# A change to a kernel

A Trainium2 kernel in raw Bass. Each change is traced through the code before it is run; then its result is given, and at the end why.

## The inputs

From the reference program:

~~~python
D_MODEL = 1024
BATCH = 1
SEQ = 256
DEPTH = 1
HEAD_DIM_A = 64
N_HEADS_A = 8
WIDTH_A = N_HEADS_A * HEAD_DIM_A
DILATED_BRANCHES = ((128, 1), (512, 4), (2048, 16))
N_HEADS_B = 8
QK_NOPE_DIM = 64
QK_ROPE_DIM = 32
V_HEAD_DIM = 64
QK_HEAD_DIM_B = QK_NOPE_DIM + QK_ROPE_DIM
Q_LORA_RANK = 768
KV_LORA_RANK = 256
WIDTH_B = N_HEADS_B * V_HEAD_DIM
ROPE_THETA = 10000.0
MIX_WIDTH = WIDTH_A + WIDTH_B
D_FF = 4 * D_MODEL
REL_BUCKETS = 32
REL_MAX_DIST = 2048
Q_BLOCK = 128
EPS = 1e-6
IN_SPLITS = (WIDTH_A, WIDTH_A, WIDTH_A, Q_LORA_RANK, KV_LORA_RANK, QK_ROPE_DIM)
IN_WIDTH = sum(IN_SPLITS)
DEPTH_2 = 2
PLE_DIM = 256
N_HEADS = 16
HEAD_DIM = 64
ATT_DIM = N_HEADS * HEAD_DIM
NSA_KV_HEADS = 4
NSA_KV_DIM = NSA_KV_HEADS * HEAD_DIM
CMP_BLOCK = 32
CMP_STRIDE = 16
CMP_HIDDEN = 256
SEL_BLOCK = 64
SEL_TOPN = 16
WINDOW = 512
NSA_Q_BLOCK = 64
NSA_PROJ = ATT_DIM + 6 * NSA_KV_DIM + 3 * N_HEADS
MOBA_KV_HEADS = 4
MOBA_KV_DIM = MOBA_KV_HEADS * HEAD_DIM
MOBA_BLOCK = 256
def setup_inputs(seed=0):
    out = dict(first_inputs(seed))
    for name, value in second_inputs(seed + 1).items():
        if name != "x":
            out[name + "_2"] = value
    return out
def setup_inputs(seed=0):
    import zlib
    import numpy as np
    out = dict(_drawn_inputs(seed))
    spreads = {}
    factors = {'qnorm_a_g': 4.199,
     'knorm_a_g': 4.011,
     'cq_norm_g': 5.852,
     'ckv_norm_g': 3.437,
     'qnorm_b_g': 3.586,
     'knorm_b_g': 3.232,
     'ln_ple_2': 5.016,
     'a_q_norm_2': 6.274,
     'a_k_norm_2': 4.851,
     'a_ck_pos_2': 7.173,
     'kv_norm_2': 3.31,
     'k_norm_shared_2': 5.31,
     'b_q_norm_2': 5.324,
     'moe_b_group_2': 6.15,
     'moe_b_expert_2': 3.996}
    for name, (base, spread) in spreads.items():
        noise = np.random.default_rng([zlib.crc32(name.encode()), seed]).standard_normal(out[name].shape)
        drawn = base * np.exp(spread * noise) if base else spread * noise
        out[name] = jnp.asarray(drawn.astype(out[name].dtype))
    for name, factor in factors.items():
        out[name] = (out[name] * factor).astype(out[name].dtype)
    return out
~~~

## The kernel

This version passes the check below. Parts that the changes do not touch are left out, as marked.

~~~python
import math
import numpy as np
TOKENS, TILES, P = 256, 2, 128
D_MODEL, KB = 1024, 8
HEADS_A, DIM_A = 8, 64
Q_RANK, KV_RANK, NOPE, ROPE = 768, 256, 64, 32
DIM_B = NOPE + ROPE
IN_WIDTH = 3 * HEADS_A * DIM_A + Q_RANK + KV_RANK + ROPE
NSA_WIDTH = 1024 + 6 * 256 + 48
HEADS, KV_HEADS, DIM = 16, 4, 64
N_CMP, CMP_PAD = 15, 16
EXPERTS, GROUPS, PER_GROUP = 32, 4, 8
# ... lines 13 to 15 left out
SLOTS, SLOT, PAIRS = 8, 1024, 4
# ... lines 17 to 19 left out
TABLE = {}
# ... lines 21 to 27 left out
ROUTE = {}
_at = 0
for _name, _width in (("place", SORTED), ("before", 128), ("ones", 128), ("first", 64), ("bounds", 64), ("expert", 32),
# ... lines 31 to 34 left out
def route_table():
    t = np.zeros((P, ROUTE_WIDTH), np.float32)
    def put(name, value, rows=P):
        at, width = ROUTE[name]
        t[:rows, at:at + width] = value
    q, e = np.arange(P)[:, None], np.arange(EXPERTS)
    put("place", np.arange(SORTED)[None])
    put("before", q < np.arange(P)[None])
# ... lines 43 to 63 left out
def constant_table():
    t = np.zeros((P, TABLE_WIDTH), np.float32)
    def put(name, value, rows=P):
        at, width = TABLE[name]
        t[:rows, at:at + width] = value.reshape(rows, width)
# ... lines 69 to 82 left out
    group, block = np.arange(KV_HEADS * CMP_PAD) // CMP_PAD, np.arange(KV_HEADS * CMP_PAD) % CMP_PAD
    put("spread", (block[:, None] == np.arange(P)[None] % CMP_PAD) & (group[:, None] % 2 == np.arange(P)[None] // 64),
# ... lines 85 to 97 left out
def build_program(nc, a, out):
# ... lines 99 to 109 left out
    bank = ctx.enter_context(nc.psum_tensor("bank", [P, 8, 512], F32))
    region = -(-nc.sbuf_base // 32) * 32
    ring = sb("ring", [P, SLOTS * SLOT + PAIRS * 2 * SLOT])
# ... lines 113 to 121 left out
    x_high = sb("x_high", [P, KB, TOKENS], F32R)
# ... lines 123 to 132 left out
    weight_parts = nc.alloc_sbuf_tensor_at("weight_parts", [P, PAIRS, 2, SLOT], F32R,
# ... lines 134 to 136 left out
    x_low = nc.alloc_sbuf_tensor_at("x_low", [P, KB, TOKENS], F32R, offset=work_at + 4096)
# ... lines 138 to 145 left out
    HIGH, LOW = 0, 1
    value_banks = bank[:, 6:8, :].rearrange("p t (h x d) -> p t h x d", h=4, x=2)
    def const(name, n=P):
        at, width = TABLE[name]
        return table[0:n, at:at + width]
# ... lines 151 to 231 left out
    counts = sb("counts", [EXPERTS, P])
# ... lines 233 to 258 left out
    turned, act_turned, dve_turned = sem("turned"), sem("act_turned"), sem("dve_turned")
    lin_made, act_took, dve_took = sem("lin_made"), sem("act_took"), sem("dve_took")
# ... lines 261 to 308 left out
    splits = []
    unit_at = []
    unit_waits = []
    def chunk(view_of, src, n_places, user):
# ... lines 313 to 316 left out
        for q in places:
            if last_user[q] is not None and last_user[q] not in waits:
                waits.append(last_user[q])
            last_user[q] = user
        uses[at] += 1
        view = view_of(ring[:, at * SLOT:(at + n_places) * SLOT])
        chunks.append(dict(view=view, src=src, waits=waits, landed=(landed[at], 16 * uses[at])))
        return chunks[-1]
    def units():
        stage = len(unit_at)
        unit_at.append(len(chunks))
        per = UNIT // SLOT
        waits = [[u for u in last_user[per * q:per * (q + 1)] if u] for q in range(RAW)]
        waits[RAW - 1].append((lin_made, splits[-1]["made"]))
        unit_waits.append(waits)
        for q in range(SLOTS):
            last_user[q] = (down_split, OPEN + UNITS * (stage + 1))
        next_place[0] = 0
    def expert_units():
        layer = len(unit_at) - 1
        unit_at.append(len(chunks))
        per = UNIT // SLOT
        waits = [[u for u in last_user[per * q:per * (q + 1)] if u] for q in range(DEPTH)]
        for q in range(2, DEPTH):
            waits[q].append((lin_made, splits[-1]["made"]))
        unit_waits.append(waits)
        for q in range(SLOTS):
            last_user[q] = (ex_down, BLOCKS * layer + BLOCKS - DEPTH + q // per + 1)
        next_place[0] = 0
    def stage_done(stage):
        return (down_made, OPEN + UNITS) if stage == 1 else (ex_down, BLOCKS * (stage - 1))
    lins = []
    made = [0]
    took = {"act": 0, "dve": 0}
    def took_sem(engine):
        return act_took if engine == "act" else dve_took
    def linear(w, k, n_cols, operand, dest, kind, norm=None, norm_part=0, at=0, halved_end=False):
        jobs = []
        wide = [512] * (n_cols // 512)
        if n_cols % 512:
            rest = n_cols % 512 + (wide.pop() if n_cols % 512 < 256 else 0)
            wide += [rest] if rest <= 512 else [rest // 2, rest - rest // 2]
        if halved_end:
            wide += [256, wide.pop() - 256]
        c0 = at
        for width in wide:
            group = []
            for t in range(TILES):
                engine = "dve" if kind == "add" or (kind == "copy" and t == 1) else "act"
                took[engine] += 1
                group.append(dict(m=len(lins), width=width, t=t, operand=operand, dest=dest[:, t, c0:c0 + width],
                                  kind=kind, engine=engine, took=took[engine],
                                  scale=norm and norm["parts"][norm_part][3]["scale"][:, t:t + 1],
                                  rooted=norm and norm["rooted"] + norm_part + 1))
                lins.append(group[-1])
            numbers = []
            for kp in range(0, k, 2):
                number = len(splits)
                c = chunk(lambda x: x[:, 0:2 * width].rearrange("p (k n) -> p k n", k=2),
                          w.rearrange("(p k) n -> p k n", k=k)[:, kp:kp + 2, c0:c0 + width], 1,
                          (weights_split, number + 1))
                splits.append(dict(chunk=c, width=width, made=made[0] + TILES, stage=len(unit_at)))
                numbers.append(number)
                for t, job in enumerate(group):
                    job["made"] = made[0] + t + 1
                made[0] += TILES
            for job in group:
                job["splits"] = numbers
            jobs += group
            c0 += width
        return run(jobs)
    def run(jobs):
        for job in jobs:
            job["end"] = jobs[-1]["splits"][-1]
        return jobs
    turns = []
    turn_took = {"act": 0, "dve": 0}
    def turn(source, k, dests):
        jobs = []
        view = source.rearrange("p t (c k) -> p t k c", k=k)
# ... lines 397 to 406 stand in the diff
        counts = {}
        for engine in ("act", "dve"):
            turn_took[engine] += 1
            counts[engine] = turn_took[engine]
        turns.append(dict(m=len(turns), j=0, view=view, dests=[(dest, gain)], keys=True, counts=counts))
        return turns[-1:]
    def turn_pairs(view, dest, gain):
        jobs = []
        for j in range(0, 4, 2):
            counts = {}
            for engine in ("act", "dve"):
                turn_took[engine] += 1
                counts[engine] = turn_took[engine]
            jobs.append(dict(m=len(turns), j=j, view=view, dests=[(dest, gain)], pairs=True, counts=counts))
            turns.append(jobs[-1])
        return jobs
    def turn_heads(view, n, dest, gain):
        d = dest.shape[0]
        jobs = []
        for j in range(0, n, 2):
            engine = ("act", "dve")[len(turns) % 2]
            turn_took[engine] += 1
            jobs.append(dict(m=len(turns), j=j, view=view, dests=[(dest, gain)], heads=d,
                             counts={engine: turn_took[engine]}))
            turns.append(jobs[-1])
        return jobs
    roots = []
    stat_at = [0]
    def root(n, dim, n_part=P):
        w = stat_at[0]
        stat_at[0] += 6 * n
        v = [stat[0:n_part, w + i * n:w + (i + 1) * n] for i in range(6)]
        roots.append(dict(m=len(roots), sum=v[0], root=v[1], mean=v[2], tmp=v[3], first=v[4], scale=v[5], dim=dim))
        return roots[-1]
    def heads(view, n, d):
        return view.rearrange("p t (h d) -> p t h d", d=d)
    def scales(r, lo, n):
        return r["scale"].rearrange("p (t h) -> p t h", t=TILES)[:, :, lo:lo + n]
    norms = []
    def norm(sources):
        n = dict(m=len(norms), parts=[(s, d, w, root(TILES, w)) for s, d, w in sources],
                 sums=sum(len(x["parts"]) for x in norms) * TILES,
                 rooted=sum(len(x["parts"]) for x in norms))
        norms.append(n)
        return n
    n_mix = norm([(h, rows, D_MODEL)])
    t_mix = turn(h, KB, [(x_high, gains["norm_mix_g"], x_low)])
    x_parts = (x_high, x_low)
    l_lat = linear(a["w_in"], KB, Q_RANK + KV_RANK + ROPE, x_parts, proj, "copy", n_mix, at=1536)
    l_qa = linear(a["w_in"], KB, 512, x_parts, proj, "copy", n_mix, at=0)
    l_ka = linear(a["w_in"], KB, 512, x_parts, proj, "copy", n_mix, at=512)
    n_lat = norm([(proj[:, :, 1536:2304], rows[:, :, 0:Q_RANK], Q_RANK),
                  (proj[:, :, 2304:2560], rows[:, :, Q_RANK:Q_RANK + KV_RANK], KV_RANK)])
    t_cq = turn(proj[:, :, 1536:2304], 6, [(cq_high, gain_cq, cq_low)])
    t_ckv = turn(proj[:, :, 2304:2560], 2, [(ckv_high, gain_ckv, ckv_low)])
    l_uq = linear(a["w_uq"], 6, Q_RANK, (cq_high, cq_low), qb, "copy", n_lat, 0)
    l_ukv = linear(a["w_ukv"], 2, 1024, (ckv_high, ckv_low), kvb, "copy", n_lat, 1)
    l_va = linear(a["w_in"], KB, 512, x_parts, proj, "copy", n_mix, at=1024)
    run(l_lat + l_qa + l_ka + l_uq + l_ukv + l_va)
    r_a = root(32, DIM_A)
    r_bq = root(16, DIM_B)
    r_bk = root(16, DIM_B)
    qa, ka, vb_q, vb_k = (heads(x, 8, d) for x, d in ((proj[:, :, 0:512], 64), (proj[:, :, 512:1024], 64), (qb, 96),
                                                      (kb, 96)))
    qaT, kaT, qbT, kbT = turned_heads(0, 4, P), turned_pairs(8), turned_heads(16, 8, 96), turned_heads(24, 8, 96)
    t_a = (turn_heads(heads(proj[:, :, 0:512], 4, P), 4, qaT, head_gain[:, 0:1]) +
           turn_pairs(heads(proj[:, :, 512:1024], 4, P), kaT, head_gain[:, 1:2]))
    t_b = [job for i in range(0, 8, 2) for view, dest in ((vb_q, qbT), (vb_k, kbT))
           for job in turn_heads(view[:, :, i:i + 2], 2, dest[:, i:i + 2], None)]
    t_mix1 = turn(mix, KB, [(x_high, None, x_low)])
    l_o = linear(a["w_o"], KB, D_MODEL, x_parts, h, "add")
    n_ffn = norm([(h, rows, D_MODEL)])
    t_ffn = turn(h, KB, [(x_high, gains["norm_ffn_g"], x_low)])
    units()
    n_nsa = norm([(h, rows, D_MODEL)])
    t_nsa = turn(h, KB, [(x_high, gains["ln_mix0"], x_low)])
# ... lines 483 to 493 left out
    cmp_chunks.append(load_compressor(1))
# ... lines 495 to 504 left out
    t_mix2 = turn(mix, KB, [(x_high, None, x_low)])
# ... lines 506 to 508 left out
    def moe_and_ple(layer):
# ... lines 510 to 514 left out
        t_ple[layer] = turn(h, KB, [(x_high, gains[f"ln_ple{layer}"], x_low)])
# ... lines 516 to 519 left out
    t_moba = turn(h, KB, [(x_high, gains["ln_mix1"], x_low)])
# ... lines 521 to 534 left out
    t_mix3 = turn(mix, KB, [(x_high, None, x_low)])
# ... lines 536 to 539 left out
    def attention(cores):
        s = dict(first=n_heads[0], cores=cores, heads=[x for c in cores for x in c["heads"]])
        n_heads[0] += len(s["heads"])
        return s
    def core(heads_here, at, gate=None, add=False):
        return dict(heads=heads_here, at=at, gate=gate, add=add)
    att_a = attention([core([dict(q=qaT[:, h_ // 2], k=kaT[:, h_ % 2, h_ // 2], v=(proj, 1024 + 64 * h_), bias="toep", head=h_)
                             for h_ in range(c, c + 4)], c) for c in (0, 4)])
    att_b = attention([core([dict(q=qbT[:, h_], k=kbT[:, h_], v=(kvb, 64 + 128 * h_), bias="causal", head=h_)
                             for h_ in range(c, c + 4)], 8 + c) for c in (0, 4)])
    att_n = attention([core([dict(q=nqT[:, 2 * g + r // 2], k=kT[:, r % 2, g // 2, g % 2], v=(proj, v_at + 64 * g), bias="alibi",
                                  head=4 * g + r) for r in range(4)], 4 * g, gate, gate == 2)
                       for g in range(KV_HEADS) for kT, v_at, gate in ((nksT, 1792, 1), (nkwT, 2304, 2))])
    att_m = attention([core([dict(q=mqT[:, 2 * g + r // 2], k=mkT[:, r % 2, g // 2, g % 2],
# ... lines 554 to 556 left out
    def load_small(dest, src):
        small.append((dest, src))
# ... lines 559 to 565 left out
    for i, src in enumerate((a["qnorm_a_g"], a["knorm_a_g"], a["a_q_norm_2"][0], a["a_k_norm_2"][0, 0],
# ... lines 567 to 572 left out
    for i, (pos, w2) in enumerate((("a_ck_pos_2", "a_ck_w2_2"), ("a_cv_pos_2", "a_cv_w2_2"))):
# ... lines 574 to 580 left out
        load_small(embed[:, i], a["p_2"][i, 0].rearrange("(t p) n -> p t n", p=P))
    load_small(rel[:, :], a["rel_bias"])
    load_small(routes[:, :], a["routes"])
    load_small(pos_i[:, :], a["positions"][0].rearrange("(t p) -> p t", p=P))
    def wait_small(eng):
        eng.wait_ge(small_loaded, 16 * len(small))
    def wait_table(eng):
        eng.wait_ge(table_loaded, 16)
    def act_norm(act, n):
        for i, (src, dest, width, r) in enumerate(n["parts"]):
            for t in range(TILES):
                nc.scalar.activation(dest[:, t, :], src[:, t, :], ACT.Square,
                                     accum_out=r["sum"][:, t:t + 1]).then_inc(squares_summed, 1)
            act.wait_ge(squares_summed, n["sums"] + TILES * (i + 1))
            act_root(act, r)
    def act_norm_squares(act, n):
        (src, dest, width, r), = n["parts"]
        for t in range(TILES):
            nc.scalar.activation(dest[:, t, :], src[:, t, :], ACT.Square,
                                 accum_out=r["sum"][:, t:t + 1]).then_inc(squares_summed, 1)
        act.wait_ge(squares_summed, n["sums"] + TILES)
    def act_root(act, r):
        nc.scalar.activation(r["root"], r["sum"], ACT.Sqrt, scale=1.0 / r["dim"],
                             bias=eps[0:r["sum"].shape[0], 0:1]).then_inc(roots_taken, 1)
    dve_steps = [0]
    def dve_link(dve, ins):
        dve_steps[0] += 1
        ins.then_inc(dve_step, 1)
        dve.wait_ge(dve_step, dve_steps[0])
    def dve_root(dve, r, signal=None):
        dve.wait_ge(roots_taken, r["m"] + 1)
        dve_link(dve, nc.vector.reciprocal(r["first"], r["root"]))
        dve_link(dve, nc.vector.tensor_scalar(r["mean"], r["sum"], 1.0 / r["dim"], EPS, ALU.mult, ALU.add))
        dve_link(dve, nc.vector.tensor_tensor(r["tmp"], r["first"], r["first"], ALU.mult))
        dve_link(dve, nc.vector.tensor_tensor(r["mean"], r["tmp"], r["mean"], ALU.mult))
        dve_link(dve, nc.vector.tensor_scalar(r["tmp"], r["mean"], -0.5, 1.5, ALU.mult, ALU.add))
        last = nc.vector.tensor_tensor(r["scale"], r["first"], r["tmp"], ALU.mult)
        if signal is None:
            dve_link(dve, last)
        else:
            last.then_inc(signal, 1)
    def dve_norm(dve, n):
        for i, (src, dest, _, r) in enumerate(n["parts"]):
            dve_root(dve, r, rooted)
    def wait_turn_bank(pe, j):
        if j["m"] >= 4:
            before = turns[j["m"] - 4]["counts"]
            if "act" in before:
                pe.wait_ge(act_turned, before["act"])
            if "dve" in before:
                pe.wait_ge(dve_turned, before["dve"])
    def pe_turn_tiles(pe, jobs, ready):
        for t in range(TILES):
            pe.wait_ge(*ready[t])
            for j in jobs:
                if t == 0:
                    wait_turn_bank(pe, j)
                for kk in range(2):
                    mm = nc.tensor.transpose(bank[:, 4 + j["m"] % 4, kk * 256 + t * P:kk * 256 + (t + 1) * P],
                                             j["view"][:, t, j["j"] + kk, :], ident)
                if t == TILES - 1:
                    mm.then_inc(turned, 1)
    def pe_turn(pe, jobs):
        for j in jobs:
            wait_turn_bank(pe, j)
            b = 4 + j["m"] % 4
            for kk in range(2):
                for t in range(TILES):
                    mm = nc.tensor.transpose(bank[0:j.get("heads", P), b, kk * 256 + t * P:kk * 256 + (t + 1) * P],
                                             j["view"][:, t, j["j"] + kk, :], ident)
            mm.then_inc(turned, 1)
    def take_turn(eng, jobs, engine):
        for j in jobs:
            if engine not in j["counts"]:
                continue
# ... lines 656 to 661 stand in the diff
                (dest, gain), = j["dests"]
                half, other = (0, 1) if engine == "act" else (1, 0)
                pairs = bank[:, b, :].rearrange("p (g n) -> p g n", g=2)
                for at in (half, other):
                    src = pairs[64 * half:64 * half + 64]
                    to = dest[64 * at:64 * at + 64, at, :, half, :]
                    scale = gain[64 * half:64 * half + 64]
                    last = (nc.scalar.activation(to, src, ACT.Copy, scale=scale) if engine == "act" else
                            nc.vector.tensor_scalar(to, src, scale, None, ALU.mult))
                last.then_inc(act_turned if engine == "act" else dve_turned, 1)
                continue
            if "pairs" in j:
                (dest, gain), = j["dests"]
                half = 0 if engine == "act" else 1
                src = bank[64 * half:64 * half + 64, b, :]
                to = dest[64 * half:64 * half + 64, half, j["j"]:j["j"] + 2, :].rearrange("p c n -> p (c n)")
                scale = gain[64 * half:64 * half + 64]
                last = (nc.scalar.activation(to, src, ACT.Copy, scale=scale) if engine == "act" else
                        nc.vector.tensor_scalar(to, src, scale, None, ALU.mult))
                last.then_inc(act_turned if engine == "act" else dve_turned, 1)
                continue
            if "heads" in j:
                d = j["heads"]
                (dest, gain), = j["dests"]
                src, to = bank[0:d, b, :], dest[:, j["j"]:j["j"] + 2, :].rearrange("p h n -> p (h n)")
                if engine == "act":
                    last = nc.scalar.copy(to, src) if gain is None else nc.scalar.activation(to, src, ACT.Copy,
                                                                                             scale=gain)
                else:
                    last = (nc.vector.tensor_copy(to, src) if gain is None else
                            nc.vector.tensor_scalar(to, src, gain, None, ALU.mult))
                last.then_inc(act_turned if engine == "act" else dve_turned, 1)
                continue
            for d in j["dests"]:
                dest, gain = d[0], d[1]
                if gain is None:
                    src = bank[:, b, :].rearrange("p (k n) -> p k n", k=2)
                    to = dest[:, j["j"]:j["j"] + 2, :]
                    if engine == "act":
                        last = nc.scalar.copy(to, src)
                    elif split:
                        last = nc.vector.tensor_tensor(d[2][:, j["j"]:j["j"] + 2, :], src, to, ALU.subtract)
                    else:
                        last = nc.vector.tensor_copy(to, src)
                    continue
                for kk in range(2):
                    k = j["j"] + kk
                    src = bank[:, b, kk * 256:kk * 256 + 256]
                    if engine == "act":
                        last = nc.scalar.activation(dest[:, k, :], src, ACT.Copy, scale=gain[:, k:k + 1])
                    elif split:
                        last = nc.vector.scalar_tensor_tensor(out=d[2][:, k, :], in0=src, scalar=gain[:, k:k + 1],
# ... lines 714 to 733 stand in the diff
                        pe.wait_ge(took_sem(before["engine"]), before["took"])
                    n = j["width"]
                    at = (j["t"] * P, (j["t"] + 1) * P)
                    for kk in range(2):
                        for i, (x, w) in enumerate(((HIGH, HIGH), (HIGH, LOW), (LOW, HIGH))):
                            mm = nc.tensor.matmul(bank[:, j["m"] % 4, 0:n], j["operand"][x][:, 2 * c + kk, at[0]:at[1]],
                                                  weight_parts[:, number % PAIRS, w, kk * n:(kk + 1) * n],
# ... lines 741 to 746 stand in the diff
        raw_weights = x["chunk"]["view"].rearrange("p k n -> p (k n)")
        high, low = (weight_parts[:, number % PAIRS, w, 0:n] for w in (HIGH, LOW))
        if engine == "act":
            eng.wait_ge(*x["chunk"]["landed"])
            if number >= PAIRS:
                eng.wait_ge(lin_made, splits[number - PAIRS]["made"])
            if x["stage"] and (number < PAIRS or splits[number - PAIRS]["stage"] < x["stage"]):
                eng.wait_ge(*stage_done(x["stage"]))
            nc.scalar.copy(high, raw_weights).then_inc(weights_high, 1)
        else:
            eng.wait_ge(weights_high, number + 1)
            nc.vector.tensor_tensor(low, raw_weights, high, ALU.subtract).then_inc(weights_split, 1)
    def split_first(eng, jobs, engine, lo=0, hi=PAIRS):
        first = jobs[0]["splits"][0]
        for number in range(first + lo, min(first + hi, jobs[0]["end"] + 1)):
            split(eng, number, engine)
    def take_linear(eng, jobs, engine, between=None):
        for group in zip(jobs[0::2], jobs[1::2]):
            for c, number in enumerate(group[0]["splits"]):
                if between is not None and group[0] is jobs[0] and c in between:
                    between[c]()
                if number + PAIRS <= group[0]["end"]:
                    split(eng, number + PAIRS, engine)
            for j in group:
                if j["engine"] != engine:
                    continue
                eng.wait_ge(lin_made, j["made"])
                if j["rooted"]:
                    eng.wait_ge(rooted, j["rooted"])
                src = bank[:, j["m"] % 4, 0:j["width"]]
                if j["kind"] == "add":
                    nc.vector.tensor_tensor(j["dest"], j["dest"], src, ALU.add).then_inc(dve_took, 1)
                elif j["kind"] == "gate":
                    nc.scalar.activation(j["dest"], src, ACT.Sigmoid, scale=j["scale"]).then_inc(act_took, 1)
                elif j["rooted"] and engine == "act":
                    nc.scalar.activation(j["dest"], src, ACT.Copy, scale=j["scale"]).then_inc(act_took, 1)
                elif j["rooted"]:
                    nc.vector.tensor_scalar(j["dest"], src, j["scale"], None, ALU.mult).then_inc(dve_took, 1)
                elif engine == "act":
                    nc.scalar.copy(j["dest"], src).then_inc(act_took, 1)
                else:
                    nc.vector.tensor_copy(j["dest"], src).then_inc(dve_took, 1)
    def took_at(job):
        return took_sem(job["engine"]), job["took"]
    def wait_took(eng, jobs):
        for engine in ("act", "dve"):
            n = max((j["took"] for j in jobs if j["engine"] == engine), default=0)
            if n:
                eng.wait_ge(took_sem(engine), n)
    def scale_heads(engine, view, scale, signal):
        n, d = view.shape[2], view.shape[3]
        for t in range(TILES):
            last = engine.tensor_tensor(view[:, t], view[:, t], scale[:, t].unsqueeze(2).to_broadcast([P, n, d]),
                                        ALU.mult)
        last.then_inc(signal, 1)
    def probT_of(n):
        return (act_probT, dve_probT)[n % 2], n // 2 + 1
    def scores_of_pair(pe, n, pair):
        for lo, hi, keys in ((0, P, P), (P, 2 * P, 2 * P)):
            for i, x in enumerate(pair):
                rows_here = slice(64 * i, 64 * i + 64)
                at = 0 if lo == 0 else P
                mm = nc.tensor.matmul(bank[:, (n + i) % 4, at:at + keys], x["q"][rows_here, lo:hi],
                                      x["k"][rows_here, 0:keys], start=True, stop=True)
                if lo:
                    mm.then_inc(scores_made, 1)
    def scores_of_four(pe, n, four):
        for pair in (0, 2):
            if n >= 4:
                pe.wait_ge(biased, n + pair - 2)
            scores_of_pair(pe, n + pair, four[pair:pair + 2])
    def pe_attention(pe, s, compressed=False, by_four=False, between=None, before_values=None, scored=2, free=None, turned_by=None):
        def scores(n, x):
            if n >= 4:
# ... lines 821 to 842 left out
        if not by_four:
            for j in range(len(here) + 3):
                if j < len(here):
                    if j % 2 == 0:
                        wait_turned(pe, turned_by[j:j + 2])
# ... lines 848 to 853 left out
        if free is not None:
# ... lines 855 to 858 left out
        if free is None:
# ... lines 860 to 863 left out
        if between is not None:
# ... lines 865 to 867 left out
        if before_values is not None:
# ... lines 869 to 889 left out
    def exps_of(act, n):
# ... lines 891 to 893 left out
        for t, (lo, hi) in enumerate(((0, P), (P, SPAN))):
# ... lines 895 to 899 left out
    def act_attention(act, s, compressed=False, by_four=False, begun=0, later=None):
# ... lines 901 to 906 left out
        for j in range(count + 1):
# ... lines 908 to 911 left out
            if j == 2 and later is not None:
# ... lines 913 to 918 left out
    def bias_head(dve, n, x):
# ... lines 920 to 929 left out
        for t, (lo, hi) in enumerate(((0, P), (P, SPAN))):
# ... lines 931 to 934 left out
    def dve_attention(dve, s, compressed=False, by_four=False, begun=0, later=None):
# ... lines 936 to 944 left out
        def mix_core(number, c):
            dve.wait_ge(probs_made, 4 * (number + 1))
            link(nc.vector.reciprocal(share[:, :], total[:, number % 2, :]))
            share4 = share[:, :].rearrange("p (t h) -> p t h", t=TILES)
            if c["gate"] is not None:
# ... lines 950 to 952 left out
            dve.wait_ge(values_made, 4 * (number + 1))
            to = part[:, :, :].rearrange("p (t h) d -> p t h d", t=TILES) if c["add"] else here
            nc.vector.tensor_tensor(to, value_banks[:, :, :, 1, :], shares, ALU.mult).then_inc(mixed, 1)
            dve.wait_ge(mixed, number + 1)
# ... lines 957 to 959 left out
        if by_four:
            for j in range(len(here) + 4):
# ... lines 962 to 966 left out
                if j == 4 and later is not None:
# ... lines 968 to 1055 left out
            dve.wait_ge(c_values, x + 1)
            here = mix[:, x % 2, 512 * (x // 2):512 * (x // 2) + 512]
            nc.vector.tensor_tensor(here, here, bank[:, (x + 1) % 4, :], ALU.add).then_inc(c_taken, 1)
    def pe_clear(pe, n):
        for q in range(4):
            mm = nc.tensor.matmul(bank[:, q, :], zeros[0:32, 0:P], zeros[0:32, :], start=True, stop=False,
                                  skip_group_check=True)
        mm.then_inc(acc_cleared, 1)
    def unit_slot(u):
        return u % RAW, u // RAW + 1
    def in_landed_at(u):
        return 16 * unit_slot(u)[1]
    def down_landed_at(u):
        return 16 * unit_slot(u)[1]
    def sp_units(sp):
        w_in = a["w_ff1"].rearrange("(p k) (u n) -> p u k n", k=KB, n=P)
        w_down = a["w_ff2"].rearrange("(u p) n -> p u n", p=P)
        def load_in(at, u):
            sp.dma_start(raw[:, at, 0:1024].rearrange("p (k n) -> p k n", k=KB), w_in[:, u]).then_inc(in_landed[at], 16)
        def load_down(at, u):
            sp.dma_start(raw[:, at, 2048:3072], w_down[:, u, :]).then_inc(down_landed[at], 16)
        def free_slot(at):
            for wait in unit_waits[0][at]:
                sp.wait_ge(*wait)
        for at in range(RAW):
            free_slot(at)
            load_in(at, at)
            if at < RAW - 1:
                load_down(at, at)
        with sp.Fori(0, 9) as i:
            for u in range(RAW):
                sp.wait_ge(in_split, u + 1 + i * RAW)
                load_in(u, i * RAW + (u + RAW))
                sp.wait_ge(down_split, OPEN + u + i * RAW)
                load_down((u + 2) % RAW, i * RAW + (u + 2))
        for u in (27, 28):
            sp.wait_ge(in_split, u + 1)
            load_in(u % RAW, u + RAW)
            sp.wait_ge(down_split, OPEN + u)
            load_down((u + 2) % RAW, u + 2)
        sp.wait_ge(down_split, OPEN + 29)
        load_down(31 % RAW, 31)
    def up_at(layer, b):
        slot = b % DEPTH
        return up_landed[slot], 32 * (layer * (BLOCKS // DEPTH) + b // DEPTH + 1)
    def low_at(layer, b):
        slot = b % DEPTH
        return low_landed[slot], 16 * (layer * (BLOCKS // DEPTH) + b // DEPTH + 1)
    def sp_experts(sp, layer):
        gate, up = (a[w][layer].rearrange("e (p k) f -> p e k f", k=KB) for w in ("moe_w_gate_2", "moe_w_up_2"))
        low = a["moe_w_down_2"][layer].rearrange("e p n -> p e n")
        first = BLOCKS * layer
        for b in range(BLOCKS):
            slot = b % DEPTH
            if b < EXPERTS:
                at = b
            else:
                sp.wait_ge(steps_ready, layer + 1)
                at = sp.value_load(steps_i[0:1, b:b + 1], min_val=0, max_val=EXPERTS - 1)
            if b < DEPTH:
                for wait in unit_waits[layer + 1][slot]:
                    sp.wait_ge(*wait)
            else:
                sp.wait_ge(ex_up, first + b - DEPTH + 1)
            for q, w in enumerate((gate, up)):
                sp.dma_start(expert_w[:, slot, q * 1024:(q + 1) * 1024].rearrange("p (k n) -> p k n", k=KB).unsqueeze(1),
                             w[:, ds(at, 1)]).then_inc(up_landed[slot], 16)
            if b >= DEPTH:
                sp.wait_ge(ex_down, first + b - DEPTH + 1)
            sp.dma_start(expert_w[:, slot, 2048:3072].unsqueeze(1), low[:, ds(at, 1)]).then_inc(low_landed[slot], 16)
    BODY, ROUNDS = 6, 5
    def pe_in(pe, u, i=0, turned_by=()):
        b = 4 + u % 2
        pe.wait_ge(in_split, u + 1 + i * BODY)
        if u >= 2:
            pe.wait_ge(hid_scaled, u - 1 + i * BODY)
        for k in range(KB):
            if turned_by and k % 2 == 0:
                wait_turned(pe, turned_by[k // 2:k // 2 + 1])
            for n, (w, x) in enumerate(((HIGH, x_high), (HIGH, x_low), (LOW, x_high))):
                mm = nc.tensor.matmul(bank[:, b, 0:256], parts[:, u % 2, w, k * P:(k + 1) * P], x[:, k, :],
                                      start=k == 0 and n == 0, stop=k == KB - 1 and n == 2)
        mm.then_inc(hid_made, 1)
    def pe_down(pe, u, i=0):
        pe.wait_ge(down_split, OPEN + u + 1 + i * BODY)
        pe.wait_ge(hid_ready, u + 1 + i * BODY)
        for t in range(TILES):
            for x, w in ((HIGH, HIGH), (HIGH, LOW), (LOW, HIGH)):
                for half in range(2):
                    mm = nc.tensor.matmul(bank[:, 2 * t + half, :], hid_parts[:, u % 2, x, t * P:(t + 1) * P],
                                          parts[:, u % 2, w, 2048 + half * 512:2048 + (half + 1) * 512],
                                          start=False, stop=False, skip_group_check=True)
            if u == UNITS - 1 and t == 0:
                mm.then_inc(first_tile_down, 1)
        mm.then_inc(down_made, 1)
    def pe_units(pe):
        with pe.Fori(0, ROUNDS) as i:
            for u in range(BODY):
                pe_in(pe, u + 1, i)
                pe_down(pe, u, i)
        for u in range(ROUNDS * BODY, UNITS):
            if u + 1 < UNITS:
                pe_in(pe, u + 1)
            pe_down(pe, u)
    def bent_rows(u):
        return junk[:, 256 + (u % 2) * 256:512 + (u % 2) * 256]
    def act_high_in(act, u, i=0):
        act.wait_ge(in_landed[u % RAW], in_landed_at(u) + i * (BODY // RAW * 16))
        nc.scalar.copy(parts[:, u % 2, HIGH, 0:1024], raw[:, u % RAW, 0:1024]).then_inc(in_high, 1)
    def act_high_down(act, u, i=0):
        act.wait_ge(down_landed[u % RAW], down_landed_at(u) + i * (BODY // RAW * 16))
        act.wait_ge(down_made, OPEN + u - 1 + i * BODY)
        nc.scalar.copy(parts[:, u % 2, HIGH, 2048:3072], raw[:, u % RAW, 2048:3072]).then_inc(down_high, 1)
    def act_units(act):
        def step(u, i=0, last=UNITS):
            act.wait_ge(hid_made, u + 1 + i * BODY)
            nc.scalar.activation(bent_rows(u), bank[:, 4 + u % 2, 0:256], ACT.Relu).then_inc(bent, 1)
            if u + 2 < last:
                act_high_in(act, u + 2, i)
            if u + 1 < last:
                act_high_down(act, u + 1, i)
        with act.Fori(0, ROUNDS) as i:
            for u in range(BODY):
                step(u, i)
        step(UNITS - 2)
        act_norm_squares(act, n_ffn)
        step(UNITS - 1)
        act_root(act, n_ffn["parts"][0][3])
    def dve_low_in(dve, u, i=0):
        dve.wait_ge(in_high, u + 1 + i * BODY)
        nc.vector.tensor_tensor(parts[:, u % 2, LOW, 0:1024], raw[:, u % RAW, 0:1024], parts[:, u % 2, HIGH, 0:1024],
                                ALU.subtract).then_inc(in_split, 1)
    def dve_low_down(dve, u, i=0):
        dve.wait_ge(down_high, u + 1 + i * BODY)
        nc.vector.tensor_tensor(parts[:, u % 2, LOW, 2048:3072], raw[:, u % RAW, 2048:3072],
                                parts[:, u % 2, HIGH, 2048:3072], ALU.subtract).then_inc(down_split, 1)
    def dve_units(dve):
        def step(u, i=0):
            dve.wait_ge(bent, u + 1 + i * BODY)
            rows_here = bent_rows(u)
            nc.vector.tensor_tensor(rows_here, rows_here, rows_here, ALU.mult).then_inc(hid_scaled, 1)
            dve.wait_ge(hid_scaled, u + 1 + i * BODY)
            dve.wait_ge(down_made, OPEN + u - 1 + i * BODY)
            nc.vector.tensor_copy(hid_parts[:, u % 2, HIGH, :], rows_here).then_inc(hid_high, 1)
            dve.wait_ge(hid_high, u + 1 + i * BODY)
            nc.vector.tensor_tensor(hid_parts[:, u % 2, LOW, :], rows_here, hid_parts[:, u % 2, HIGH, :],
                                    ALU.subtract).then_inc(hid_ready, 1)
            if u + 2 < UNITS:
                dve_low_in(dve, u + 2, i)
            if u + 1 < UNITS:
                dve_low_down(dve, u + 1, i)
        with dve.Fori(0, ROUNDS) as i:
            for u in range(BODY):
                step(u, i)
        for u in range(ROUNDS * BODY, UNITS):
            step(u)
        dve_norm(dve, n_ffn)
# ... lines 1213 to 1225 left out
    def wait_units_added(eng, s):
        eng.wait_ge(units_added, 4 * (s + 1))
# ... lines 1228 to 1232 left out
    high_rows = x_high[:, :, :].rearrange("p k n -> p (k n)").rearrange("p (t n) -> p t n", t=TILES)
    low_rows = x_low[:, :, :].rearrange("p k n -> p (k n)").rearrange("p (t n) -> p t n", t=TILES)
# ... lines 1235 to 1246 left out
    def table_of(name, n=P):
        at, width = ROUTE[name]
        return routes[0:n, at:at + width]
# ... lines 1250 to 1274 left out
    def pe_places(pe, layer):
# ... lines 1276 to 1280 left out
        nc.tensor.matmul(bank[:, 2, 0:64], table_of("before"), chosen[:, :, :].rearrange("p t e -> p (t e)"), start=True,
# ... lines 1282 to 1285 left out
        nc.tensor.matmul(bank[:, 2, 0:64], counts[:, :], table_of("first", EXPERTS), start=False, stop=True,
                         skip_group_check=True)
        nc.tensor.matmul(bank[:, 1, 64:128], counts[:, :], table_of("bounds", EXPERTS), start=True, stop=True,
# ... lines 1289 to 1348 left out
    def tiles_of(eng, b):
        packed = eng.value_load(steps_i[0:1, b // 8:b // 8 + 1], min_val=0, max_val=4 ** 8 - 1)
# ... lines 1351 to 1391 left out
    def pe_experts(pe, layer):
        first = BLOCKS * layer
        def gate_up(b):
# ... lines 1395 to 1403 left out
            for k in range(KB):
                if k % 4 == 0:
                    pe.wait_ge(ex_split, 2 * (first + b) + k // 4 + 1)
                for n, (x, w) in enumerate(((block_high, high), (block_high, low), (block_low, high))):
# ... lines 1408 to 1437 left out
    def pe_combine(pe, layer):
        for q in range(SORT_TILES):
            pe.wait_ge(acc_split, SORT_TILES * layer + q + 1)
            for t in range(TILES):
                for half in range(2):
                    for x in (acc_high, acc_low):
                        mm = nc.tensor.matmul(bank[:, 4 + 2 * t + half, :], place_turned[:, q, t * P:(t + 1) * P],
                                              x[:, q, half * 512:(half + 1) * 512], start=q == 0 and x is acc_high,
                                              stop=q == SORT_TILES - 1 and x is acc_low)
# ... lines 1447 to 1505 left out
    def act_route(act, layer):
# ... lines 1507 to 1509 left out
        nc.scalar.copy(counts[:, :], bank[0:EXPERTS, 1, 0:1].to_broadcast([EXPERTS, P])).then_inc(counts_ready, 1)
# ... lines 1511 to 1659 left out
    def dve_moe_and_ple(dve, layer):
# ... lines 1661 to 1676 left out
        for g, (lo, hi) in enumerate(pieces):
# ... lines 1678 to 1689 left out
    def sp_chunk(sp, n):
        c = chunks[n]
        for wait in c["waits"]:
            sp.wait_ge(*wait)
        sp.dma_start(c["view"], c["src"]).then_inc(c["landed"][0], 16)
# ... lines 1695 to 1796 left out
    def _(pe):
# ... lines 1798 to 1833 left out
        pe_attention(pe, att_b, turned_by=t_b)
# ... lines 1835 to 1840 left out
        pe_in(pe, 0, turned_by=t_ffn)
# ... lines 1842 to 1855 left out
        def compress(i):
            w1 = cmp_chunks[i]["view"]
# ... lines 1858 to 1936 left out
    def _(act):
        def squares(dest, src, last=False):
# ... lines 1939 to 1992 left out
        act.wait_ge(lin_made, l_va[-1]["made"])
# ... lines 1994 to 2004 left out
        act.wait_ge(lin_made, l_o[-1]["made"])
# ... lines 2006 to 2019 left out
        for t in range(TILES):
            for q, c0 in enumerate((1536, 2048)):
# ... lines 2022 to 2114 left out
    def _(dve):
# ... lines 2116 to 2151 left out
        p2 = float(np.frombuffer((np.float32(p2).view(np.uint32) & np.uint32(0xFFFFF000)).tobytes(), np.float32)[0])
# ... lines 2153 to 2361 left out
~~~

## The check

Each version is built for the chip and then run in the instruction-level simulator with its race detector on. The run must end, and the outputs must be finite and agree with the reference within bounds. A version can fail by a data race, a semaphore race, a deadlock, NaN or inf, wrong values, a read of memory that it has not written, or a refusal by the build. The simulator fills memory that was never written with NaN and refuses most reads of bytes that still belong to an earlier tile.

## Change 1, to the kernel above

~~~diff
--- before.py
+++ after.py
@@ -397,10 +397,11 @@
         for j in range(0, k, 2):
             engines = ("act", "dve") if len(dests[0]) == 3 else (("act", "dve")[len(turns) % 2],)
             counts = {}
+            each = 2 if len(dests[0]) == 3 and dests[0][1] is not None else 1
             for engine in engines:
-                turn_took[engine] += 1
+                turn_took[engine] += each
                 counts[engine] = turn_took[engine]
-            jobs.append(dict(m=len(turns), j=j, view=view, dests=dests, counts=counts))
+            jobs.append(dict(m=len(turns), j=j, view=view, dests=dests, counts=counts, each=each))
             turns.append(jobs[-1])
         return jobs
     def turn_keys(view, dest, gain):
@@ -656,6 +657,7 @@
             eng.wait_ge(turned, j["m"] + 1)
             b = 4 + j["m"] % 4
             split = len(j["dests"][0]) == 3
+            by_block = j.get("each", 1) == 2
             if split and engine == "dve":
                 eng.wait_ge(act_turned, j["counts"]["act"])
             if "keys" in j:
@@ -714,20 +716,28 @@
                                                               in1=dest[:, k, :], op0=ALU.mult, op1=ALU.subtract)
                     else:
                         last = nc.vector.tensor_scalar(dest[:, k, :], src, gain[:, k:k + 1], None, ALU.mult)
+                    if by_block and kk == 0:
+                        last.then_inc(act_turned if engine == "act" else dve_turned, 1)
             last.then_inc(act_turned if engine == "act" else dve_turned, 1)
     def wait_turned(eng, jobs):
         for engine, s in (("act", act_turned), ("dve", dve_turned)):
             n = max((j["counts"].get(engine, 0) for j in jobs), default=0)
             if n:
                 eng.wait_ge(s, n)
+    def wait_high(pe, j, kk):
+        pe.wait_ge(act_turned, j["counts"]["act"] - (j["each"] - 1) * (1 - kk))
     def pe_linear(pe, jobs, turned_by=(), ahead=None):
         for group in zip(jobs[0::2], jobs[1::2]):
             for c, number in enumerate(group[0]["splits"]):
                 if ahead is not None and group[0] is jobs[0] and c in ahead:
                     ahead[c]()
-                if turned_by and group[0] is jobs[0]:
-                    wait_turned(pe, turned_by[c:c + 1])
                 pe.wait_ge(weights_split, number + 1)
+                made_of = turned_by[c] if c < len(turned_by) and group[0] is jobs[0] else None
+                if made_of is not None and "dve" in made_of["counts"] and "act" in made_of["counts"]:
+                    pe_chunk_in_two(pe, group, c, number, made_of)
+                    continue
+                if made_of is not None:
+                    wait_turned(pe, [made_of])
                 for j in group:
                     if c == 0 and j["m"] >= 4:
                         before = lins[j["m"] - 4]
@@ -741,6 +751,29 @@
                                                   start=c == kk == i == 0,
                                                   stop=c == len(j["splits"]) - 1 and kk == 1 and i == 2)
                     mm.then_inc(lin_made, 1)
+    def pe_chunk_in_two(pe, group, c, number, made_of):
+        for j in group:
+            if c == 0 and j["m"] >= 4:
+                before = lins[j["m"] - 4]
+                pe.wait_ge(took_sem(before["engine"]), before["took"])
+        for kk in range(2):
+            wait_high(pe, made_of, kk)
+            for j in group:
+                n = j["width"]
+                for w in (HIGH, LOW):
+                    nc.tensor.matmul(bank[:, j["m"] % 4, 0:n],
+                                     j["operand"][HIGH][:, 2 * c + kk, j["t"] * P:(j["t"] + 1) * P],
+                                     weight_parts[:, number % PAIRS, w, kk * n:(kk + 1) * n],
+                                     start=c == kk == w == 0, stop=False)
+        pe.wait_ge(dve_turned, made_of["counts"]["dve"])
+        for j in group:
+            n = j["width"]
+            for kk in range(2):
+                mm = nc.tensor.matmul(bank[:, j["m"] % 4, 0:n],
+                                      j["operand"][LOW][:, 2 * c + kk, j["t"] * P:(j["t"] + 1) * P],
+                                      weight_parts[:, number % PAIRS, HIGH, kk * n:(kk + 1) * n], start=False,
+                                      stop=c == len(j["splits"]) - 1 and kk == 1)
+            mm.then_inc(lin_made, 1)
     def split(eng, number, engine):
         x = splits[number]
         n = 2 * x["width"]
~~~

### Trace

1. Hunks in order.
 - `turn`: `each` is 2 when the destination has three entries and a gain; `turn_took` grows by `each` per engine, so `counts` on `act_turned` and `dve_turned` change; the job carries `each`.
 - `take_turn`, top: `by_block` is derived from `each`.
 - `take_turn`, gain loop: one extra increment after block kk=0.
 - `wait_high`: a wait on `act_turned`, one lower for kk=0.
 - `pe_linear`: the turn wait moves behind the `weights_split` wait; chunks of the first group with both engines in `counts` go to the new function.
 - `pe_chunk_in_two`: touches banks 0..3, `weight_parts`, HIGH/LOW operands, `lin_made`, `dve_turned`, `act_took`/`dve_took`.

2. Do increments equal the new counts? For `t_mix = turn(h, KB, [(x_high, gains["norm_mix_g"], x_low)])`, k=8 gives four jobs, j=0,2,4,6, with act and dve counts 2,4,6,8. ACT runs two `nc.scalar.activation` calls. The first takes `if by_block and kk == 0: last.then_inc(...)`, and the second is `last` when the closing `last.then_inc` runs. That is two increments on two different instructions. DVE does the same with two `scalar_tensor_tensor` calls. No instruction is incremented twice.

3. What of turns without a gain? `t_mix1 = turn(mix, KB, [(x_high, None, x_low)])` gives each=1. Its branch ends in `continue` before the new lines, so one increment reaches one count. Two-entry destinations also have each=1, and `by_block` is false for them. Key, pair and head jobs have no `each`; `j.get("each", 1)` yields 1, and they add 1 by their own code. Printed three-entry calls each pass a single destination tuple, so the kk=0 increment cannot repeat over destinations.

4. Do the old consumers still get full completion? `wait_turn_bank` reads `before["act"]` and `before["dve"]`, the totals after both blocks, so a bank 4 + m % 4 is overwritten only after both reads. DVE keeps `eng.wait_ge(act_turned, j["counts"]["act"])`, also the full total, so ACT and DVE do not read that bank together. `wait_turned` takes the maximum total; `pe_in` therefore still waits for a whole turn. Unprinted users of these semaphores cannot be judged here.

5. Can `wait_high` let PE read a block too early? For the first `t_mix` job, kk=0 waits 2 - 1 = 1, which the activation writing block 0 supplies; kk=1 waits 2. A middle job (j=4) waits 5 and 6; the last waits 7 and 8. For each=1, the subtraction is zero, so both kk wait for the one copy that writes both blocks. Could another increment supply the value? All `act_turned` increments come from ACT in job order, and the Trainium skill's PSUM page describes ScalarE queues as strict FIFO, with engine-attached updates firing on completion. The value count-1 thus belongs to this job's first block. Blocks read are `2 * c + kk`, and job c writes j=2c plus kk: they agree.

6. LOW reads. `pe.wait_ge(dve_turned, made_of["counts"]["dve"])` stands before every LOW matmul and waits for both DVE blocks. DVE may still read `dest[:, k, :]` as `in1` while PE reads HIGH, which is read against read. Does an old x_low reader lose its protection? The transposes of a new turn are issued on PE after the earlier matmuls, which the skill says complete in program order, and ACT waits `turned`; no part of that chain is altered.

7. Accumulation. For c=0, each job has its own bank `m % 4`. `start=c == kk == w == 0` is true only for kk=0, w=HIGH (HIGH is 0), once per bank. Jobs alternate between different banks, so one start does not clear the other's written bits. Per chunk and job: 4 HIGH-operand matmuls, then 2 with LOW; these are the six old products HH, HL and LH for two kk. `stop` comes at the last chunk, kk=1 of the LOW loop, the final instruction on that bank. Weight slices `kk*n:(kk+1)*n` match the old ones, and n is at most 512.

8. `lin_made`. The final loop increments once for t=0 and once for t=1, the same order that `job["made"] = made[0] + t + 1` assumes. When `lin_made` reaches t=0's number in the last chunk, all of its matmuls were issued earlier and are complete, and PE is then writing only t=1's bank. A taker reading bank m%4 meets no PE write there. `weight_parts` is freed at `made[0] + TILES`, after both jobs' LOW products, so `split` with `number - PAIRS` stays safe.

9. Could the moved waits cycle? `weights_split` and the turn wait both preceded the same matmuls before; exchanging them on PE removes no signal that PE gives between them. For c=4 and up there is no turn with k=8, since four chunks match four turns; for k=6 three match three. The wait for weights number needs ACT and DVE splits: ACT's waits for the chunk's load, from number `PAIRS` on for an older `lin_made`, and at a new stage for `stage_done`; DVE's waits for `weights_high`.

10. Both `took` waits now come first. For group (m, m+1), the waits are for jobs m-4 and m-3, one earlier pair two groups back. `take_linear` takes that pair after splitting only as far as `number + PAIRS`, and those splits wait on earlier chunks' `lin_made`. Neither take needs this group's t=0 matmul, so holding that matmul back closes no cycle.

11. Does the finer handshake stall ACT or DVE? DVE waits ACT's full turn; ACT's two activations wait only `turned`. PE waits ACT, then DVE, and gives its `lin_made` afterwards; the order in which the unprinted engine bodies call these routines is not visible, but their dependencies per chunk are a subset of the old ones.

12. Operands and names. `j["operand"][HIGH]` and `[LOW]` are the same float32r tensors as before, and PE writes only PSUM. `made_of["each"]` exists for every job of `turn`; key, pair or head jobs lack it, but every visible linear's operand is made by `turn`. `len(turned_by)` is fine for the default `()`; the call lines are left out. The summation order differs, which alters only fp32 rounding.

13. Weighing. No printed line leaves a read unordered, a count unmet or a bank restarted. The riskiest new access is PE reading the HIGH block 2c while ACT still writes block 2c+1; `pe.wait_ge(act_turned, j["counts"]["act"] - (j["each"] - 1) * (1 - kk))` together with the kk=0 increment closes it. The remaining doubt is unprinted callers. The forecast is a pass.

Verdict before the run: it passes the check (chance of passing: 89 in 100).

### Result

The version passed the check. It also gave the right result on a Trainium2 chip.

## Why change 1 passed

A near version failed with a data race:

~~~text
PsumBankConflict: PSUM bank conflict (core 0): DVE READ(bank) and the earlier Activation READ(bank) both use PSUM bank 4, partitions 0-31, and nothing orders them: the earlier instruction is Activation instruction #4 and engine DVE is only synchronized with Activation instructions through #3.
Prior Instruction I-7335 : ACT Activation out=[dt.float32r@x_high_set+256:[[2048, 128], [1, 256]]] in=[dt.float32@bank_set+2304:[[4096, 128], [1, 256]], 0, dt.float32@gain_norm_mix_g_set+1:[[8, 128], [1, 1]], 0] func=ActivationFunctionType.Copy  update:S[act_turned]++1
[cut]
~~~

From that version to this one:

~~~diff
--- before.py
+++ after.py
@@ -659,5 +659,5 @@
             split = len(j["dests"][0]) == 3
             by_block = j.get("each", 1) == 2
-            if split and engine == "dve" and not by_block:
+            if split and engine == "dve":
                 eng.wait_ge(act_turned, j["counts"]["act"])
             if "keys" in j:
@@ -713,6 +713,4 @@
                         last = nc.scalar.activation(dest[:, k, :], src, ACT.Copy, scale=gain[:, k:k + 1])
                     elif split:
-                        if by_block:
-                            eng.wait_ge(act_turned, j["counts"]["act"] - 1 + kk)
                         last = nc.vector.scalar_tensor_tensor(out=d[2][:, k, :], in0=src, scalar=gain[:, k:k + 1],
                                                               in1=dest[:, k, :], op0=ALU.mult, op1=ALU.subtract)
@@ -1166,9 +1164,7 @@
             pe.wait_ge(hid_scaled, u - 1 + i * BODY)
         for k in range(KB):
-            for n, (w, x) in enumerate(((HIGH, x_high), (LOW, x_high), (HIGH, x_low))):
-                if turned_by and n == 0:
-                    wait_high(pe, turned_by[k // 2], k % 2)
-                if turned_by and n == 2:
-                    pe.wait_ge(dve_turned, turned_by[k // 2]["counts"]["dve"] - 1 + k % 2)
+            if turned_by and k % 2 == 0:
+                wait_turned(pe, turned_by[k // 2:k // 2 + 1])
+            for n, (w, x) in enumerate(((HIGH, x_high), (HIGH, x_low), (LOW, x_high))):
                 mm = nc.tensor.matmul(bank[:, b, 0:256], parts[:, u % 2, w, k * P:(k + 1) * P], x[:, k, :],
                                       start=k == 0 and n == 0, stop=k == KB - 1 and n == 2)
~~~

The riskiest place is `take_turn`, where the change counts a three-entry turn with a gain in two increments per engine. That count invites DVE to start on a block as soon as ACT has taken it. Both blocks of a turn lie in one bank, `bank[:, b, kk * 256:kk * 256 + 256]`, so DVE would read block 0 while ACT reads block 1.

The near version did that: its full wait excluded `by_block`, and DVE waited for `j["counts"]["act"] - 1 + kk`, which is 1 for the first block of the first turn. The message names the unordered ACT read: `bank_set+2304`, which is 4 * 512 + 256, block 1 of bank 4, writing `x_high_set+256`. DVE was synchronized through ACT instruction #3, and the read is #4. The DVE instruction is cut off; it is likely the `scalar_tensor_tensor` of block 0.

Here `if split and engine == "dve":` waits for the full `j["counts"]["act"]`, now 2, so both ACT reads end before DVE's first.

The rule is in the message and in the Trainium skill's PSUM page: two engines' reads of one bank and quadrant collide, at disjoint columns too. PE may start early on block 0 because it reads `x_high` in SBUF, not that bank.

The trace in hindsight. The forecast was right. Step 4 decided it: DVE keeps the wait for ACT's full total, "so ACT and DVE do not read that bank together", the pair the near version left unordered. Steps 2 and 5 support it, with counts 2, 4, 6, 8 and waits 1 and 2, 5 and 6, 7 and 8, which recount correctly. Steps 4, 11 and 12 leave callers in left-out lines open; the simulator pass settles that these meet no race or deadlock in it, and the separate chip run gave the right result.

To carry over. When a completion count is split into one increment per block of a PSUM bank, check that the next engine to read that same bank still waits for the last block, even if the two engines only read, and at different columns.
